# A change to a kernel

A Trainium2 kernel in raw Bass. Each change is traced through the code before it is run; then its result is given, and at the end why.

## The inputs

From the reference program:

~~~python
D_MODEL = 1024
BATCH = 1
SEQ = 1024
DEPTH = 1
DEC_BATCH = 8
DEC_SEQ = 8
PAST_LEN = 4096
PAGE_SIZE = 128
N_Q_HEADS = 8
N_KV_HEADS = 2
HEAD_DIM = 64
GQA_GROUP = N_Q_HEADS // N_KV_HEADS
WINDOW = 128
ATTN_BLOCK = WINDOW
ROPE_THETA = 10000.0
N_RET_HEADS = 4
RET_KEY_DIM = 128
RET_VAL_DIM = 256
RET_CHUNK = 128
RET_THETA = 10000.0
D_FF = ((8 * D_MODEL // 3 + 127) // 128) * 128
DEEPNORM_ALPHA = (2.0 * DEPTH) ** 0.25
DEEPNORM_BETA = (8.0 * DEPTH) ** -0.25
LN_EPS = 1e-5
GN_EPS = 1e-6
NEG_INF = -1e30
Q_W = N_Q_HEADS * HEAD_DIM
KV_W = N_KV_HEADS * HEAD_DIM
RQ_W = N_RET_HEADS * RET_KEY_DIM
RV_W = N_RET_HEADS * RET_VAL_DIM
IN_SPLITS = (Q_W, KV_W, KV_W, RQ_W, RQ_W, RV_W, RV_W, D_MODEL, D_MODEL)
VALUE_GROUPS = (2, 5)
N_IN = sum(IN_SPLITS)
kernel_name = 'hybrid_swa_sink_retention_macaron_deepnorm_step'
_drawn_inputs = setup_inputs
def setup_inputs(seed: int = 0) -> dict:
    key = jax.random.key(seed)
    ks = jax.random.split(key, 16)
    f32 = jnp.float32
    W = min(WINDOW, PAST_LEN)
    x_prompt = jax.random.normal(ks[0], (BATCH, SEQ, D_MODEL), f32)
    x_sample = jax.random.normal(ks[1], (DEC_BATCH, DEC_SEQ, D_MODEL), f32)
    cache_k = jax.random.normal(ks[2], (DEPTH, DEC_BATCH, W, N_KV_HEADS, HEAD_DIM), f32)
    cache_v = jax.random.normal(ks[3], (DEPTH, DEC_BATCH, W, N_KV_HEADS, HEAD_DIM), f32) * DEEPNORM_BETA
    state_ret = jax.random.normal(ks[4], (DEPTH, DEC_BATCH, N_RET_HEADS, RET_KEY_DIM, RET_VAL_DIM), f32) * 0.5
    ln_g = 1.0 + 0.02 * jax.random.normal(ks[5], (DEPTH, 3, D_MODEL), f32)
    ln_b = 0.02 * jax.random.normal(ks[6], (DEPTH, 3, D_MODEL), f32)
    ffn_wi = jax.random.normal(ks[7], (DEPTH, 2, D_MODEL, 2 * D_FF), f32) * (D_MODEL ** -0.5)
    ffn_wo = jax.random.normal(ks[8], (DEPTH, 2, D_FF, D_MODEL), f32) * (D_FF ** -0.5) * DEEPNORM_BETA
    col_scale = jnp.concatenate([jnp.full((w,), DEEPNORM_BETA if gi in VALUE_GROUPS else 1.0, f32) for gi, w in enumerate(IN_SPLITS)])
    w_in = jax.random.normal(ks[9], (DEPTH, D_MODEL, N_IN), f32) * (D_MODEL ** -0.5) * col_scale
    attn_sinks = jax.random.normal(ks[10], (DEPTH, N_Q_HEADS), f32)
    w_br_attn = jax.random.normal(ks[11], (DEPTH, Q_W, D_MODEL), f32) * (Q_W ** -0.5)
    w_br_ret = jax.random.normal(ks[12], (DEPTH, RV_W, D_MODEL), f32) * (RV_W ** -0.5)
    w_o = jax.random.normal(ks[13], (DEPTH, D_MODEL, D_MODEL), f32) * (D_MODEL ** -0.5) * DEEPNORM_BETA
    return {'x_prompt': x_prompt, 'x_sample': x_sample, 'cache_k': cache_k, 'cache_v': cache_v,
            'state_ret': state_ret, 'ln_g': ln_g, 'ln_b': ln_b, 'ffn_wi': ffn_wi, 'ffn_wo': ffn_wo,
            'w_in': w_in, 'attn_sinks': attn_sinks, 'w_br_attn': w_br_attn, 'w_br_ret': w_br_ret, 'w_o': w_o}
def setup_inputs(seed=0):
    import zlib
    import numpy as np
    out = dict(_drawn_inputs(seed))
    spreads = {}
    factors = {}
    for name, (base, spread) in spreads.items():
        noise = np.random.default_rng([zlib.crc32(name.encode()), seed]).standard_normal(out[name].shape)
        drawn = base * np.exp(spread * noise) if base else spread * noise
        out[name] = __import__('jax').numpy.asarray(drawn.astype(out[name].dtype))
    for name, factor in factors.items():
        out[name] = (out[name] * factor).astype(out[name].dtype)
    return out
~~~

## The kernel

This version passes the check below. Parts that the changes do not touch are left out, as marked.

~~~python
from contextlib import ExitStack
import numpy as np
import concourse.bass as bass
from concourse import mybir
F32 = mybir.dt.float32
FR = mybir.dt.float32r
ACT = mybir.ActivationFunctionType
ALU = mybir.AluOpType
AXX = mybir.AxisListType.X
P = 128
D = 1024
KT = D // P
# ... lines 13 to 18 left out
NT = (T + P - 1) // P
# ... lines 20 to 25 left out
NG = 3
TG = 3 * P
# ... lines 28 to 30 left out
RAW = 3
MSLOTS = 4
AHEAD_M = 3
NP_PHASE = 66
NPIECES = NG * NP_PHASE
# ... lines 36 to 77 left out
def build_timeline(G):
# ... lines 79 to 99 left out
    first = [("GB", f) for f in range(gates_before_attention(G))]
    gates = gates[len(first):]
    quick = [("SGB", f) for _, f in first]
    s += [first[0], quick[0], ("B", 2), ("PVQ", 3), first[1], quick[1]] + su(3, 0) + [("GN", 3), first[2], quick[2]] + su(3, 1)
    s += ([first[3], quick[3]] if last else []) + [("T", 3), first[-1], quick[-1], ("B", 3), ("KVA", 0)] + ([("KC", 0)] if last else [])
    s += [("QA", 0), ("RQ", 0), ("TRK", 0), ("RQ", 1)]
    s += [("MB", f) for _, f in first]
# ... lines 107 to 122 left out
    while gates:
# ... lines 124 to 133 left out
STAGE_PIECES = {"P": 4, "G": 1, "G2": 1, "B": 2, "GB": 1, "GA": 1, "QA": 4, "KVA": 2, "A": 1, "WO": 2}
def numbered_timeline():
    out, n = [], 0
    for G in range(NG):
        for kind, x in build_timeline(G):
            g = G + {"+": 1, "-": -1}.get(kind[-1], 0)
            out.append((kind.strip("+-"), g, x, n))
            n += STAGE_PIECES.get(kind, 0)
        assert n == (G + 1) * NP_PHASE
    return out
TIMELINE = numbered_timeline()
gate_piece = {(G, kind, x): n for kind, G, x, n in TIMELINE if kind in ("GB", "GA")}
def xt_base(v):
# ... lines 147 to 152 stand in the diff
    return block_order().index((ci, p))
def blocks_made(ci, p=None):
    return 1 + max(block_place(ci, u) for u in (range(4) if p is None else (p,)))
def block_bank(ci, p):
    if ci in EARLY:
        return E_BANKS[(2 * p + ci) % 4]
    i = LATE.index(ci)
    if p < 2:
        return L_BANKS[i] if i < 4 else p
    return L_BANKS[(5 * p + i) % 4]
def bank_freed(ci, p):
# ... lines 164 to 176 left out
def weight_op(f, g, n):
    if g == 0:
        n = {2: 3, 3: 4, 4: 2, 5: 6, 6: 5}.get(n, n)
    return 11 * (UNITS * f + g) - 6 + n
def piece_sources(w):
    def cols(src, off, width, k0, nk):
        return src.rearrange("(k p) n -> p k n", p=P)[:, k0:k0 + nk, off:off + width]
    out = [None] * NPIECES
    for G_, kind, x, n in [(G, k, x, n) for k, G, x, n in TIMELINE]:
        for i in range(STAGE_PIECES.get(kind, 0)):
# ... lines 187 to 198 left out
            elif kind == "B":
                r = x * DV + i * P
                out[n + i] = [(D, 0, w["w_br_ret"][r:r + P, :].rearrange("p (k n) -> p k n", k=1))]
            elif kind == "A":
                out[n + i] = [(256, 0, cols(w["w_br_attn"], x * 256, 256, 0, 4))]
            elif kind == "WO":
                r = (2 * x + i) * P
                out[n + i] = [(D, 0, w["w_o"][r:r + P, :].rearrange("p (k n) -> p k n", k=1))]
    return out
def raw_counts(sources):
    total, out = [0] * RAW, []
    for n in range(NPIECES):
        total[n % RAW] += 16 * (len(sources[n]) if sources[n] else 1)
        out.append(total[n % RAW])
    return out
def hybrid_layer(nc, w, c, o):
    sources = piece_sources(w)
    RAW_AT = raw_counts(sources)
    with ExitStack() as ctx:
# ... lines 218 to 245 left out
        y = at("y", 2 * K, NT * D)
        s1, q_g2, u2_h2, u1_h1, g1 = [at(n, o * K, D) for o, n in ((2, "s1"), (26, "q_g2"), (34, "u2_h2"), (30, "u1_h1"), (18, "g1"))]
        ws1, ws2 = at("ws1", 6 * K, D), at("ws2", 22 * K, D)
# ... lines 249 to 252 left out
        wa11, wa12, wa21, wa22 = [at(n, o * K, D) for o, n in ((54, "wa11"), (58, "wa12"), (70, "wa21"), (74, "wa22"))]
        u_at = (62, 78, 10)
        u_both = [at(f"u_both{i}", u_at[i] * K, 2 * D, FR) for i in range(3)]
        u_hi, u_lo = [t[:, 0:D] for t in u_both], [t[:, D:2 * D] for t in u_both]
        xs1, xs2, xd = [at(n, (86 + 2 * i) * K, 512, FR) for i, n in enumerate(("xs1", "xs2", "xd"))]
        xc_hi = [at(f"xc_hi{i}", (92 + 16 * i) * K, 4 * HALF, FR) for i in range(PRODS)]
        xc_lo = [at(f"xc_lo{i}", (100 + 16 * i) * K, 4 * HALF, FR) for i in range(PRODS)]
# ... lines 260 to 265 left out
        h_hi, h_lo, b_hi, b_lo = [[at(f"{n}{i}", (92 + 2 * j + 8 * i) * K, 512, FR) for i in range(3)]
                                  for j, n in enumerate(("h_hi", "h_lo", "b_hi", "b_lo"))]
        hsx = at("hsx", 116 * K, NJ * 2 * SR, FR)
# ... lines 269 to 271 left out
        ln_gd, ln_bd = at("ln_g_down", 116 * K, D), at("ln_b_down", 120 * K, D)
        ln_gm, ln_bm = at("ln_g_mix", 38 * K, D), at("ln_b_mix", 42 * K, D)
        top = [46 * K]
        def stack(name, cols, dt=F32):
            top[0] += cols
            return at(name, top[0] - cols, cols, dt)
# ... lines 278 to 285 left out
        orT_hi, orT_lo = stack("orT_hi", 2 * TG, FR), stack("orT_lo", 2 * TG, FR)
# ... lines 287 to 295 left out
        oaT_hi, oaT_lo = stack("oaT_hi", 4 * TG, FR), stack("oaT_lo", 4 * TG, FR)
        a1 = top[0]
        kcT, vc = stack("kcT", DB * P), stack("vc", DB * P)
        prob = stack("prob", 2 * 1024)
        probT = stack("probT", 1024)
        a1_top = top[0]
        top = [74 * K]
        mT_hi, mT_lo = stack("mT_hi", 6 * TG, FR), stack("mT_lo", 6 * TG, FR)
        top = [max(r_top, a1_top, top[0])]
        racc = stack("racc", KT * TG)
        rst = stack("rst", 5 * DV)
        ka_prev, va_prev = stack("ka_prev", P), stack("va_prev", P)
# ... lines 308 to 314 stand in the diff
        att_mask = stack("att_mask", 2 * 2 * WIN)
        att_mask_s = stack("att_mask_s", 2 * 192)
        batch_cols = stack("batch_cols", DB * SR)
        cs_att = stack("cs_att", 3 * 2 * 32)
# ... lines 319 to 324 stand in the diff
        x_loaded = [sem(f"x_loaded{t}") for t in range(NT)]
        const_loaded, squares_loaded = sem("const_loaded"), sem("squares_loaded")
        ln_affine_v = sem("ln_affine_v")
        ln_rows_down, ln_rows_mix = sem("ln_rows_down"), sem("ln_rows_mix")
        cs_loaded = sem("cs_loaded")
        xt_done, xT_hi_ready, xT_lo_ready = sem("xt_done"), sem("xT_hi_ready"), sem("xT_lo_ready")
        a_loaded = [sem(f"a_loaded{i}") for i in range(4)]
# ... lines 332 to 337 stand in the diff
            sem(n) for n in ("s1_ready", "q_ready", "c11_ready", "u3_ready", "u2_ready", "u1_ready", "c12_ready")]
        g1_ready, g2_ready, h1_ready, h2_ready = [sem(n) for n in ("g1_ready", "g2_ready", "h1_ready", "h2_ready")]
        h1_spilled, h2_spilled = sem("h1_spilled"), sem("h2_spilled")
        fs_ready, fold_done, sg_ready, hs_ready = [sem(n) for n in ("fs_ready", "fold_done", "sg_ready", "hs_ready")]
        y_spilled = [sem(f"y_spilled{t}") for t in range(NT)]
        d_loaded = [sem(f"d_loaded{i}") for i in range(3)]
        d_hi_ready, d_lo_ready, step_done, tile_out = [sem(n) for n in ("d_hi_ready", "d_lo_ready", "step_done", "tile_out")]
        tile_done = sem("tile_done")
        s_sum, s_ready, s_spilled = sem("s_sum"), sem("s_ready"), sem("s_spilled")
        t1_ready, t2_ready, t3_ready, t4_ready = [sem(n) for n in ("t1_ready", "t2_ready", "t3_ready", "t4_ready")]
        hsx_hi_ready, hsx_lo_ready, es_ready = sem("hsx_hi_ready"), sem("hsx_lo_ready"), sem("es_ready")
# ... lines 349 to 363 left out
        as_done, sm_read, nmx_ready, exp_done, p_ready = [sem(n) for n in ("as_done", "sm_read", "nmx_ready", "exp_done", "p_ready")]
        ap_done, pT_ready, av_done, oa_hi_ready, oa_lo_ready = [
            sem(n) for n in ("ap_done", "pT_ready", "av_done", "oa_hi_ready", "oa_lo_ready")]
        cache_loaded, kc_tr, kcT_ready = sem("cache_loaded"), sem("kc_tr"), sem("kcT_ready")
        m_ready, m_hi_ready, m_lo_ready = sem("m_ready"), sem("m_hi_ready"), sem("m_lo_ready")
        wo_done, wacc_done = sem("wo_done"), sem("wacc_done")
        prev_zeroed = sem("prev_zeroed")
        gs_folded = sem("gs_folded")
        low_copied, v_folded = sem("low_copied"), sem("v_folded")
        qkv_tile, rope_src = sem("qkv_tile"), sem("rope_src")
        out_stored = sem("out_stored")
# ... lines 375 to 381 stand in the diff
        def fr(ap):
            return ap.bitcast(F32)
        def y_tile(t):
            return y[0:rows_of(t), t * D:(t + 1) * D]
        def bank(b, rows=P, off=0, n=BANK):
            return ps[0:rows, b * BANK + off:b * BANK + off + n]
        def split_hi(eng, n):
# ... lines 389 to 394 stand in the diff
            eng.wait_ge(hi_ready, n + 1)
            s = n % RAW
            nc.vector.tensor_tensor(wslot(n, True), raw[:, s * D:(s + 1) * D], fr(wslot(n, False)),
                                    ALU.subtract).then_inc(lo_ready, 1)
        w_src = (wa11, wa12, ws2, wa21, ws1, wa22, ws2)
        def u_slot(g, i):
            return (PRODS * g + i) % 3
        def xc_cols(t, p):
            return t[:].rearrange("p (k c) -> p k c", k=4)[:, :, p * P:(p + 1) * P]
        def xs_cols(t, half):
            return t[:].rearrange("p (k c) -> p k c", k=4)[:, :, half * SR:(half + 1) * SR]
# ... lines 406 to 417 left out
        def wait_chunk_source(eng, i, k):
            if i == 0:
                eng.wait_ge(x11_loaded[k], 16)
            elif i == B12:
                eng.wait_ge(x12_loaded[k // 2], 16)
            elif i == 1:
                eng.wait_ge(x21_loaded, 16)
            elif i == 6:
                eng.wait_ge(x22_loaded, 16)
            else:
                eng.wait_ge(xb_sum, chunk_sum(i, k))
        def plain_sample(b, xs, s, first, last):
            both = u_both[s][:].rearrange("p (v k n) -> p k v n", v=2, k=4)
            out = bank(b).rearrange("p (v n) -> p v n", v=2)
            for k in range(4):
                ins = nc.tensor.matmul(out, xs[:, k * P:(k + 1) * P], both[:, k], start=first and k == 0, stop=last and k == 3)
# ... lines 434 to 436 left out
        def block_source(c, p):
# ... lines 438 to 440 left out
            return y[:, t * D + h * 512:t * D + (h + 1) * 512]
# ... lines 442 to 446 left out
        def loads_landed(f, t):
            per = [16 * sum(STEP_LOADS[u // KD] for u in range(n + 1) if u % 3 == t % 3) for n in (t, STEPS - 1)]
# ... lines 449 to 453 left out
        def y_half(t, half):
            return y[0:rows_of(t), t * D + half * 512:t * D + (half + 1) * 512]
# ... lines 456 to 460 left out
            return bank(b, SR, off, n), ps[SR:2 * SR, b * BANK + off:b * BANK + off + n]
        def sample_heads(dst):
            for par in range(2):
                pr = slice(par * HD, (par + 1) * HD)
                for nkv in range(HKV):
                    src = ps[pr, 2 * BANK + nkv * 256:2 * BANK + (nkv + 1) * 256]\
                        .rearrange("p (b h s t) -> p h s b t", b=DB, h=2, s=2)[:, :, par]
                    out = dst[pr, 2 * nkv * TG:(2 * nkv + 2) * TG].rearrange("p (h c) -> p h c", h=2)[:, :, 2 * P:2 * P + SR]
                    yield par, nkv, src, out.rearrange("p h (b t) -> p h b t", b=DB)
        class Pace:
# ... lines 471 to 477 stand in the diff
                ahead = AHEAD_M if first + count < NPIECES - 3 else 2
                held = count if count == 2 else 1
                self.upto(first + count + ahead - held + 1 if count != 2 else first + 2 + MSLOTS - 2)
            def stage_part(self, first, count, part):
                self.upto(first + part + MSLOTS - 1)
        block = ctx.enter_context(nc.Block())
        @block.sync
        def _(sp):
            def load_x(t, f):
                if f == 0:
# ... lines 488 to 490 left out
                sp.dma_start(y_tile(t), src).then_inc(x_loaded[t], 16)
            def load_a(f, g, b):
                if g:
                    sp.wait_ge(u_dve, weight_op(f, g - 1, (5, 10, 7, 9)[b]) if f or g > 1 else (2, 3, 4, 5)[b])
# ... lines 495 to 498 left out
                sp.dma_start(dst[:].rearrange("p (k n) -> p k n", k=4), wi[:, k0:k0 + 4, c0:c0 + 2 * P])\
                  .then_inc(a_loaded[b], 16)
            def load_step(f, t):
# ... lines 502 to 505 left out
                if t == 0:
                    sp.wait_ge(u_dve, weight_op(f, UNITS, 0))
                    sp.wait_ge(prod_done, product(f, UNITS - 1, 4))
                if t == 2:
                    sp.wait_ge(prod_done, product(f, UNITS - 1, 6))
                if t == KD:
                    sp.wait_ge(prod_done, product(f, UNITS, 0))
                if t >= 3:
                    sp.wait_ge(d_lo_ready, STEPS * f + t - 2)
                spilled = h1_spilled if blk < 2 else h2_spilled if blk == 2 else s_spilled
                sp.wait_ge(spilled, 16 * (UNITS * f + k + 1))
                sp.dma_start(h_raw[s][:], h_d[:, k, blk, :]).then_inc(d_loaded[s], 16)
                if q == 0:
                    sp.dma_start(part(b11_t3, k), even[:, 0:512]).then_inc(d_loaded[s], 16)
                elif q == 1:
                    sp.dma_start(part(b21_t4, k), odd[:, 0:512]).then_inc(d_loaded[s], 16)
                    sp.dma_start(b_raw[s][:], even[:, 512:D]).then_inc(d_loaded[s], 16)
                elif q in (2, 4):
                    sp.dma_start(b_raw[s][:], odd[:, 512:D]).then_inc(d_loaded[s], 16)
            def store_y(t):
                wait_affine(sp, 2, t)
                dst = o["y_prompt"][0, t * P:(t + 1) * P, :] if t < NT - 1 else o["y_sample"].rearrange("b t d -> (b t) d")
                sp.dma_start(dst, y_tile(t)).then_inc(y_stored, 16)
            def ffn(f):
# ... lines 530 to 532 left out
                for t in range(STEPS):
                    load_step(f, t)
                    if t == 2 * KD:
                        sp.wait_ge(h1_spilled, 16 * UNITS * (f + 1))
                        sp.wait_ge(h2_spilled, 16 * UNITS * (f + 1))
                        sp.wait_ge(s_spilled, 16 * UNITS * (f + 1))
# ... lines 539 to 542 left out
                if f:
                    for u in range(4):
                        store_y(u)
            def spill_y(t):
                wait_affine(sp, 1, t)
                sp.dma_start(y_d[0:rows_of(t), t, :], y_tile(t)).then_inc(y_spilled[t], 16)
            def load_piece(n):
                if n >= RAW:
                    sp.wait_ge(lo_ready, n - RAW + 1)
                s = n % RAW
                for width, off, src in sources[n]:
# ... lines 554 to 559 stand in the diff
                             src.rearrange("(k p) c -> p k c", p=P)).then_inc(landed, 16)
            for k in range(4):
                load_xt(x11, 0, 0, k, 1, x11_loaded[k])
            for i in range(2):
                load_xt(x12, 0, 1, 2 * i, 2, x12_loaded[i])
            load_a(0, 0, 1)
            load_xt(x21_s3, 1, 0, 0, 4, x21_loaded)
            load_xt(x22, 1, 1, 0, 4, x22_loaded)
            sp.dma_start(xst[:].rearrange("p (k c) -> p k c", k=KT),
                         w["x_sample_t"].rearrange("(k p) c -> p k c", p=P)).then_inc(xst_loaded, 16)
# ... lines 570 to 577 stand in the diff
            for b in (0, 1, 2):
                load_a(1, 0, b)
            for t in (0, 4, 1, 5, 2, 3):
                spill_y(t)
            sp.wait_ge(piece_used, NPIECES)
            load_a(1, 0, 3)
            for t in (6, 7, 8):
                spill_y(t)
            ffn(1)
            store_y(8)
            store_y(4)
            wait_affine(sp, 2, 5)
            sp.dma_start(o["y_prompt"][0, 5 * P:6 * P, 0:512], y_half(5, 0)).then_inc(y_stored, 16)
            sp.wait_ge(ln_affine, affine_count(2, 5)[1] + 1)
            sp.dma_start(o["y_prompt"][0, 5 * P:6 * P, 512:D], y_half(5, 1)).then_inc(y_stored, 16)
            sp.wait_ge(y_stored, 16 * (NT + 2))
        @block.gpsimd
        def _(pool):
# ... lines 596 to 606 left out
            def load_ln_rows(k, g_rows, b_rows, loaded):
                pool.dma_start(g_rows[:], w["ln_g"][0, k:k + 1, :].to_broadcast([P, D])).then_inc(loaded, 16)
                pool.dma_start(b_rows[:], w["ln_b"][0, k:k + 1, :].to_broadcast([P, D])).then_inc(loaded, 16)
# ... lines 610 to 634 left out
            def combos(p):
# ... lines 636 to 641 left out
                else:
                    pool.wait_ge(piece_used, NPIECES - 2)
# ... lines 644 to 647 left out
                b11, b12 = y[:, p * D:p * D + 512], y[:, (p + 4) * D:(p + 4) * D + 512]
                b21, b22 = y[:, p * D + 512:(p + 1) * D], y[:, (p + 4) * D + 512:(p + 5) * D]
# ... lines 650 to 671 left out
            def ffn(f):
# ... lines 673 to 702 left out
                if f:
# ... lines 704 to 707 left out
                    nc.gpsimd.tensor_tensor(y_half(5, 1), y_half(5, 1), ln_bd[:, 512:D], ALU.add).then_inc(ln_affine, 1)
# ... lines 709 to 711 left out
            for kind, G, x, n in TIMELINE:
# ... lines 713 to 717 left out
                elif kind == "P" and G == NG - 1 and x == 0:
                    pool.wait_ge(piece_used, n)
# ... lines 720 to 740 left out
                elif kind == "KVA" and G == NG - 1:
                    pool.wait_ge(piece_used, n)
# ... lines 743 to 763 left out
        def _(act):
# ... lines 765 to 821 left out
            def w_hi(f, g, i):
# ... lines 823 to 834 left out
                elif local == 1 and f:
                    act.wait_ge(piece_used, NPIECES - 2)
                copy(u_hi[u_slot(g, i)][:], w_src[i][:], u_hi_ready)
            def plain_hi(n):
# ... lines 839 to 843 left out
                if n == 1:
                    copy(u_hi[0][:, 512:D], wa11[:, 512:D], u_hi_ready)
# ... lines 846 to 970 left out
            pace.upto(MSLOTS + 1)
# ... lines 972 to 981 left out
            for kind, G, x, n in TIMELINE:
                g = HR * G + x
                TGn = tokens_of(G)
                k = STAGE_PIECES.get(kind, 0)
# ... lines 986 to 989 left out
                elif kind == "P":
# ... lines 991 to 994 left out
                    for t in range(3 if G < NG - 1 else 2):
                        R = rows_of(3 * G + t)
                        if G == NG - 1 and t == 1:
                            act.wait_ge(piece_used, n + 4)
# ... lines 999 to 1006 left out
                elif kind == "G2":
                    act.wait_ge(piece_used, n + 1)
# ... lines 1009 to 1039 left out
                elif kind in ("SGB", "SGA"):
                    act.wait_ge(piece_used, gate_piece[G, kind[1:], x] + 1)
# ... lines 1042 to 1115 left out
                elif kind == "A":
                    act.wait_ge(m_ready, KT * G + 2 * x + 2)
                    if x >= 3:
                        wo_n = [nn for kk, gg, xx, nn in TIMELINE if (kk, gg, xx) == ("WO", G, x - 3)][0]
                        act.wait_ge(piece_used, wo_n + 2)
# ... lines 1121 to 1136 left out
            act.wait_ge(piece_used, NPIECES)
# ... lines 1138 to 1151 left out
            act.dma_start(o["y_prompt"][0, 7 * P:8 * P, 512:D], y_half(7, 1)).then_inc(y_stored, 16)
        @block.vector
        def _(dve):
# ... lines 1155 to 1164 left out
            def xT_evac(v, t, dst_hi, dst_lo, width, col):
# ... lines 1166 to 1168 left out
                hi = fr(dst_hi[:].rearrange("p (k c) -> p k c", c=width)[:, :, col:col + R])
                lo = dst_lo[:].rearrange("p (k c) -> p k c", c=width)[:, :, col:col + R]
                ins = tt(lo, pair, hi, ALU.subtract)
# ... lines 1172 to 1175 left out
            def ln_stats(t):
                R = rows_of(t)
                for q in range(2):
                    ins = nc.vector.bn_stats(st6[0:R, 12 * t + 6 * q:12 * t + 6 * q + 6],
                                             y[0:R, t * D + 512 * q:t * D + 512 * q + 512])
# ... lines 1181 to 1203 left out
            def block_lo(ci, p):
                dve.wait_ge(xb_hi, 32 + blocks_made(ci, p))
                tt(xc_cols(xc_lo[ci], p), quad(block_bank(ci, p)), fr(xc_cols(xc_hi[ci], p)), ALU.subtract)\
# ... lines 1207 to 1213 left out
            def chunk_lo(i, k):
# ... lines 1215 to 1217 left out
                tt(chunk(xc_lo[split_at(i)], k), chunk_source(i, k), fr(chunk(xc_hi[split_at(i)], k)), ALU.subtract)\
# ... lines 1219 to 1228 left out
            def first_sample_combos():
# ... lines 1230 to 1233 left out
                tt(xs_cols(xs1, 1), x1, fr(xs_cols(xs1, 0)), ALU.subtract).then_inc(xs_dve, 1)
                tt(xs_cols(xs2, 1), x2, fr(xs_cols(xs2, 0)), ALU.subtract).then_inc(xs_dve, 1)
                dve.wait_ge(xs_act, 3)
                tt(xs_cols(xd, 1), four(xst_d, SR), fr(xs_cols(xd, 0)), ALU.subtract).then_inc(xs_dve, 1)
            def sample_combos():
# ... lines 1239 to 1243 left out
                tt(xs_cols(xs2, 1), x2, fr(xs_cols(xs2, 0)), ALU.subtract).then_inc(xs_dve, 1)
                tt(xs_cols(xs1, 1), x1, fr(xs_cols(xs1, 0)), ALU.subtract).then_inc(xs_dve, 1)
                dve.wait_ge(xs_act, 3 + 4)
                tt(xs_cols(xd, 1), dd, fr(xs_cols(xd, 0)), ALU.subtract).then_inc(xs_dve, 1)
            def w_lo(f, g, i):
# ... lines 1249 to 1254 left out
                tt(u_lo[s][:], w_src[i][:], fr(u_hi[s][:]), ALU.subtract).then_inc(u_dve, 1)
# ... lines 1256 to 1277 left out
            def step_lo(f, t):
# ... lines 1279 to 1290 left out
                tt(h_lo[s][:], h_raw[s][:], fr(h_hi[s][:]), ALU.subtract)
                tt(b_lo[s][:], step_source(q, k, s), fr(b_hi[s][:]), ALU.subtract).then_inc(d_lo_ready, 1)
# ... lines 1293 to 1297 left out
            def sample_lo(f, j0, j1):
                dve.wait_ge(hsx_hi_ready, 2 * f + (1 if j0 == 0 else 2))
                tt(hsx_cols(j0, j1, 1), hs_cols(j0, j1), fr(hsx_cols(j0, j1, 0)), ALU.subtract).then_inc(hsx_lo_ready, 1)
# ... lines 1301 to 1335 left out
            def plain_lo(n):
                dve.wait_ge(u_hi_ready, n + 1)
                if n < 2:
                    cols = slice(n * 512, (n + 1) * 512)
                    tt(u_lo[0][:, cols], wa11[:, cols], fr(u_hi[0][:, cols]), ALU.subtract).then_inc(u_dve, 1)
                else:
                    s = (n - 1) % 3
                    tt(u_lo[s][:], (wa12, wa21, wa22)[n - 2][:], fr(u_hi[s][:]), ALU.subtract).then_inc(u_dve, 1)
# ... lines 1344 to 1447 left out
            def product_evac(f, q):
                if q == 1:
                    last_y.clear()
                for i in range(4):
                    src = bank(down_bank(q, i))
                    product_done(f, q, i)
                    if q == 1:
                        dve.wait_ge(tile_out, 28 * f + 4)
                        tt(part(c11, i), part(u_sum, i), src, ALU.add).then_inc(tile_out, 1)
                    elif q in (2, 5):
# ... lines 1458 to 1465 stand in the diff
                        y_out(f, q, i, 1, 1.0, src)
                    elif q == 6:
                        y_out(f, q, i + 4, 0, 1.0, src)
                if q in (1, 4):
                    out = es_b if q == 1 else es_a
                    dve.wait_ge(es_ready, 3 * f + (1 if q == 1 else 2))
                    tt(out[:], es_a[:], bank(7), ALU.add).then_inc(es_ready, 1)
            def half_stats(t, half):
                dve.wait_ge(dve_step, last_y[t, half])
                return mark(nc.vector.bn_stats(st6[:, 12 * t + 6 * half:12 * t + 6 * half + 6], y_half(t, half)))
# ... lines 1476 to 1479 left out
                else:
                    dve.wait_ge(tile_out, 28 * f + 21 + t)
                    ln_stats(t)
            def second_half_stats(t):
                R = rows_of(t)
                link(nc.vector.bn_stats(st6[0:R, 12 * t + 6:12 * t + 12], y_half(t, 1)))
                nc.vector.bn_aggr(mv[0:R, 2 * t:2 * t + 2], st6[0:R, 12 * t:12 * t + 12]).then_inc(ln_aggr, 1)
            def sample_half_stats(f):
                t = NT - 1
                dve.wait_ge(y8_out, 2 * f + 1)
# ... lines 1490 to 1496 stand in the diff
                q, r = t // KD, t % KD
                if q >= 2 and r == 1:
                    product_evac(f, q - 1)
                if q == 4 and 4 <= r <= 7:
                    i = r - 4
                    dve.wait_ge(tile_out, 28 * f + 12)
                    y_add(i, 1, 1.0, part(u_sum, i))
                    y_add(i, 0, ALPHA, part(c11, i))
                if q == 6 and 2 <= r <= 5:
                    i = r - 2
# ... lines 1507 to 1567 left out
            pace.upto(MSLOTS)
# ... lines 1569 to 1571 left out
            pace.upto(MSLOTS + 1)
# ... lines 1573 to 1575 left out
            def fold_halves(dst, b, off, n):
                lo, hi = halves(b, off, n)
                link(nc.vector.tensor_copy(dst, lo))
# ... lines 1579 to 1595 left out
            for kind, G, x, n in TIMELINE:
# ... lines 1597 to 1599 left out
                k = STAGE_PIECES.get(kind, 0)
# ... lines 1601 to 1612 left out
                elif kind == "P":
# ... lines 1614 to 1617 left out
                    for t in range(3):
# ... lines 1619 to 1621 left out
                        else:
                            dve.wait_ge(piece_used, n + 4)
# ... lines 1624 to 1648 left out
                elif kind == "G2" and G == NG - 1:
                    dve.wait_ge(piece_used, n + 1)
# ... lines 1651 to 1722 left out
                elif kind == "T":
# ... lines 1724 to 1726 left out
                    hi = fr(orT_hi[:].rearrange("p (e c) -> p e c", e=2)[:, :, 0:TGn])
                    lo = orT_lo[:].rearrange("p (e c) -> p e c", e=2)[:, :, 0:TGn]
                    tt(lo, src, hi, ALU.subtract).then_inc(or_lo_ready, 1)
                elif kind == "B":
                    for f in range(KT):
                        if f < KT - 1:
                            dve.wait_ge(b_done, 7 * g + f + 1)
                        else:
                            dve.wait_ge(piece_used, n + 2)
# ... lines 1736 to 1749 left out
                elif kind == "KVA":
                    dve.wait_ge(piece_used, n + 2)
# ... lines 1752 to 1768 left out
                elif kind == "RQ":
                    t = x
                    R = rows_of(3 * G + t)
                    if t == 0:
                        dve.wait_ge(piece_used, n)
# ... lines 1774 to 1831 left out
                elif (kind == "AV" and x % 2 == 1) or kind == "SV":
# ... lines 1833 to 1835 left out
                    if kind == "SV":
                        for (par, nkv, src, hi), (_, _, _, lo) in zip(sample_heads(oaT_hi), sample_heads(oaT_lo)):
                            ins = tt(lo, src, fr(hi), ALU.subtract)
                        ins.then_inc(oa_lo_ready, 1)
                        continue
                    hi = fr(oaT_hi[:].rearrange("p (k c) -> p k c", k=4)[:, :, t * P:t * P + R])
                    lo = oaT_lo[:].rearrange("p (k c) -> p k c", k=4)[:, :, t * P:t * P + R]
                    tt(lo, bank(2).rearrange("p (k c) -> p k c", k=4)[:, :, 0:R], hi, ALU.subtract).then_inc(oa_lo_ready, 1)
                elif kind == "A":
                    dve.wait_ge(piece_used, n + 1)
# ... lines 1846 to 1856 left out
                    hi = fr(mT_hi[:, b:b + 2 * TG].rearrange("p (f c) -> p f c", f=2)[:, :, 0:TGn])
                    lo = mT_lo[:, b:b + 2 * TG].rearrange("p (f c) -> p f c", f=2)[:, :, 0:TGn]
                    tt(lo, src, hi, ALU.subtract).then_inc(m_lo_ready, 1)
                elif kind == "WO":
                    for q in range(6):
# ... lines 1862 to 1869 left out
                        else:
                            dve.wait_ge(piece_used, n + 2)
                        ysl = y[0:R, t * D + (q % 2) * 512:t * D + (q % 2) * 512 + 512]
# ... lines 1873 to 1891 left out
            dve.wait_ge(piece_used, NPIECES)
# ... lines 1893 to 1909 left out
            tt(y_half(7, 1), bank(LAST_BANK[7] + 1), ln_bd[:, 512:D], ALU.add).then_inc(ln_affine_v, 1)
        @block.tensor
        def _(pe):
            mm = nc.tensor.matmul
            def three(out, a_hi, a_lo, b_hi, b_lo, first, last):
                mm(out, a_hi, b_hi, start=first, stop=False)
                mm(out, a_hi, b_lo, start=False, stop=False)
                return mm(out, a_lo, b_hi, start=False, stop=last)
            def xT_pe(v, t):
# ... lines 1919 to 1923 left out
                for k in range(KT):
                    ins = nc.tensor.transpose(ps[:, base + k * P:base + k * P + R], y[0:R, t * D + k * P:t * D + (k + 1) * P],
# ... lines 1926 to 1973 left out
            def sample_combos():
# ... lines 1975 to 1977 left out
                for k in range(KT):
                    ins = nc.tensor.transpose(ps[:, 4 * BANK + k * SR:4 * BANK + (k + 1) * SR],
                                              y[0:SR, t * D + k * P:t * D + (k + 1) * P], ident[0:SR, 0:SR])
# ... lines 1981 to 2008 left out
            def sample_product(f, g, i):
                s = u_slot(g, i)
                xs, b, first, last = {0: (xs1, 6, True, False), 1: (xs2, 6, False, True),
# ... lines 2012 to 2016 left out
                for k in range(4):
                    ins = mm(out, xs[:, k * P:(k + 1) * P], both[:, k], start=first and k == 0, stop=last and k == 3)
# ... lines 2019 to 2028 left out
            def up_product(f, g, i):
# ... lines 2030 to 2055 left out
                for j in range(2):
# ... lines 2057 to 2063 left out
                    if g == 0 and i == 2 and j == 0:
                        pe.wait_ge(xs_dve, 4 * f + 4)
                        for first in range(2):
                            sample_product(f, 0, first).then_inc(prod_done, 1)
# ... lines 2068 to 2137 left out
                for i in (0, 1):
                    for t in (last, last + 1):
                        down_tile(f, 6, i, t % KD, t % 3)
                pe.wait_ge(d_lo_ready, STEPS * f + last + 3)
                for i in (0, 1):
                    down_tile(f, 6, i, KD - 1, (last + 2) % 3).then_inc(tile_done, 1)
                for t in (last, last + 1, last + 2):
                    ins = down_tile(f, 6, 2, t % KD, t % 3)
                ins.then_inc(tile_done, 1)
                for t in (last, last + 1, last + 2):
                    down_tile(f, 6, 3, t % KD, t % 3).then_inc(step_done, 1)
# ... lines 2149 to 2155 stand in the diff
                        for t in range(3):
                            R = rows_of(3 * G + t)
                            a = k * TG + t * P
                            if R == SR:
                                out, pair = bank(b0 + t, P, 0, width), xg_hi[:, a:a + 2 * SR]
                                mm(out, pair, wh[:, kk * width:(kk + 1) * width], start=k == 0, stop=False)
                                ins = mm(out, pair, wl[:, kk * width:(kk + 1) * width], start=False, stop=k == KT - 1)
                                continue
                            ins = three(bank(b0 + t, R, 0, width), xg_hi[:, a:a + R], xg_lo[:, a:a + R],
                                        wh[:, kk * width:(kk + 1) * width], wl[:, kk * width:(kk + 1) * width],
                                        k == 0, k == KT - 1)
                            if tile and k == KT - 1 and t < 2:
                                ins.then_inc(tile, 1)
# ... lines 2169 to 2175 stand in the diff
                                xg_hi[:, k * TG:k * TG + TGn], xg_lo[:, k * TG:k * TG + TGn], k == 0, k == KT - 1)
                ins.then_inc(piece_used, 1)
            for kind, G, x, n in TIMELINE:
                g = HR * G + x
                TGn = tokens_of(G)
                last_group = G == NG - 1
                if kind == "XT":
                    pe.wait_ge(m_ready, KT * (G - 1) + min(2 * x + 6, KT))
                    wait_affine(pe, 0, 3 * G + x)
                    xT_pe(3 * G + x, 3 * G + x)
                elif kind == "P":
# ... lines 2187 to 2286 left out
                elif kind == "T":
                    pe.wait_ge(gn_done, g + 1)
                    if x < HR - 1:
                        pe.wait_ge(gs_ready, g + 2)
                    elif last_group:
                        pe.wait_ge(st_ready, 2 * HR)
                    for e in range(2):
                        for t in range(3):
                            R = rows_of(3 * G + t)
                            ins = nc.tensor.transpose(bank((4 if x < HR - 1 else 6) + e, P, t * P, R), orow[0:R, t * DV + e * P:t * DV + (e + 1) * P],
# ... lines 2297 to 2303 stand in the diff
                            pe.wait_ge(qkT_ready, 2 * min(HR * (G + 1), g + 3) + f - 2)
                        if g or f >= 3:
                            pe.wait_ge(racc_done, 8 * g + max(f - 2, 0))
                        for e in range(2):
                            fs = slice(f * P, (f + 1) * P)
                            ins = three(bank([2, 0, 1][f % 3], n=TGn), wslot(n + e, False)[:, fs], wslot(n + e, True)[:, fs],
                                        orT_hi[:, e * TG:e * TG + TGn], orT_lo[:, e * TG:e * TG + TGn], e == 0, e == 1)
                        if f < KT - 1:
                            ins.then_inc(b_done, 1)
                    ins.then_inc(piece_used, 2)
# ... lines 2314 to 2421 left out
                elif kind == "SV":
# ... lines 2423 to 2426 left out
                    for par in range(2):
                        for q in range(4):
                            nkv, bh = q // 2, q % 2
                            c0 = 2 * BANK + q * P
                            rows = slice(par * HD, (par + 1) * HD)
                            mm(ps[rows, c0:c0 + P], va[0:SR, 3 * P + nkv * HD:3 * P + (nkv + 1) * HD],
                               probT[0:SR, 512 + q * P:512 + (q + 1) * P], start=True, stop=False)
                            for b4 in range(4):
                                b = bh * 4 + b4
                                ins = mm(ps[rows, c0 + b4 * 32:c0 + (b4 + 1) * 32],
                                         vc[:, b * P + nkv * HD:b * P + (nkv + 1) * HD],
# ... lines 2438 to 2444 stand in the diff
                    if x == 2:
                        pe.wait_ge(m_ready, KT * G + 2)
                    if x == 3:
                        pe.wait_ge(m_ready, KT * G + 4)
                    b0 = 0 if x % 2 == 0 else 3
                    for f2 in range(2):
                        for k in range(4):
                            cs = slice(k * 256 + f2 * P, k * 256 + (f2 + 1) * P)
                            ins = three(bank(b0 + f2, n=TGn), wslot(n, False)[:, cs], wslot(n, True)[:, cs],
# ... lines 2454 to 2460 stand in the diff
                    mb = (x % 3) * 2 * TG
                    for q in range(6):
                        t, half = q // 2, q % 2
                        R = rows_of(3 * G + t)
                        k = 24 * G + 6 * x + q
                        if 6 * x + q >= 4:
                            pe.wait_ge(wacc_done, k - 3)
                        for f2 in range(2):
                            a = mb + f2 * TG + t * P
                            ins = three(bank([2, 5, 6, 7][(6 * x + q) % 4], R), mT_hi[:, a:a + R], mT_lo[:, a:a + R],
                                        wslot(n + f2, False)[:, half * 512:(half + 1) * 512],
# ... lines 2472 to 2474 left out
                    ins.then_inc(piece_used, 2)
# ... lines 2476 to 2484 left out
def affine_count(k, t):
    mine = t in DVE_AFFINE[k]
    n = sum((u in DVE_AFFINE[q]) == mine for q in range(k + 1) for u in range(NT)
# ... lines 2488 to 2534 left out
_OUTS = [("y_prompt", (1, SEQ, D)), ("y_sample", (DB, DT, D)), ("kcp", (1, 1, WIN, HKV, HD)), ("vcp", (1, 1, WIN, HKV, HD)),
         ("rp", (1, 1, HR, DK, DV)), ("kcs", (1, DB, WIN, HKV, HD)), ("vcs", (1, DB, WIN, HKV, HD)),
         ("rs", (1, DB, HR, DK, DV))]
def kernel(**inputs):
# ... lines 2539 to 2542 left out
    for name in _INS:
        a = np.ascontiguousarray(inputs[name])
        arrays[f"in_{name}"] = a
        w[name] = nc.dram_tensor(f"in_{name}", a.shape, F32, kind="ExternalInput").ap()
    for name in ("w_in", "w_br_attn", "w_br_ret", "w_o"):
        w[name] = w[name][0]
    for name, a in (("x_prompt_t", inputs["x_prompt"]), ("x_sample_t", inputs["x_sample"])):
        a = np.ascontiguousarray(np.asarray(a).reshape(-1, D).T)
        arrays[f"in_{name}"] = a
        w[name] = nc.dram_tensor(f"in_{name}", a.shape, F32, kind="ExternalInput").ap()
# ... lines 2553 to 2557 left out
    for name, a in consts.items():
        arrays[f"c_{name}"] = a
        c[name] = nc.dram_tensor(f"c_{name}", a.shape, F32, kind="ExternalInput").ap()
    for name, shape in _OUTS:
        o[name] = nc.dram_tensor(f"out_{name}", shape, F32, kind="ExternalOutput").ap()
# ... lines 2563 to 2565 left out
~~~

## The check

Each version is built for the chip and then run in the instruction-level simulator with its race detector on. The run must end, and the outputs must be finite and agree with the reference within bounds. A version can fail by a data race, a semaphore race, a deadlock, NaN or inf, wrong values, a read of memory that it has not written, or a refusal by the build. The simulator fills memory that was never written with NaN and refuses most reads of bytes that still belong to an earlier tile.

## Change 1, to the kernel above

~~~diff
--- before.py
+++ after.py
@@ -147,6 +147,20 @@
     return 3 if v >= 3 and v % 3 == 1 else 0
 def slot_of(n):
     return n % MSLOTS
+FIRST_USE = {(kind, x, i): n + i for kind, G, x, n in TIMELINE if G == 0 for i in range(STAGE_PIECES.get(kind, 0))}
+SPLIT_IN = {n + i: FIRST_USE[kind, x, i] for kind, G, x, n in TIMELINE
+            if kind in STAGE_PIECES and n >= NP_PHASE for i in range(STAGE_PIECES[kind])}
+def stored_count(n):
+    return 16 * (n // MSLOTS + 1)
+def fetched_count(n):
+    return 16 * sum(u % MSLOTS == n % MSLOTS for u in range(NP_PHASE, n + 1))
+def x_landed(t, f):
+    pieces = 0
+    if t < MSLOTS:
+        pieces = sum(n % MSLOTS == t for n in range(NP_PHASE))
+    elif t < 2 * MSLOTS:
+        pieces = sum(n % MSLOTS == t - MSLOTS for n in range(NP_PHASE, NPIECES))
+    return 32 + f * 16 * (1 + pieces)
 def block_order():
     return [(ci, p) for kind, p in HEAD for ci in {"E": EARLY, "L": LATE, "U": ()}[kind]]
 def block_place(ci, p):
@@ -308,7 +322,7 @@
         tA, tB = stack("tA", 512), stack("tB", 512)
         sig = stack("sig", KT * TG)
         raw = stack("raw", RAW * D)
-        w_hi4, w_lo4 = stack("w_hi4", MSLOTS * D, FR), stack("w_lo4", MSLOTS * D, FR)
+        w_both4 = stack("w_both4", MSLOTS * 2 * D, FR)
         xg_hi, xg_lo = stack("xg_hi", KT * TG, FR), stack("xg_lo", KT * TG, FR)
         ret_mask = stack("ret_mask", HR * P)
         ret_mask_s = stack("ret_mask_s", HR * SR)
@@ -319,6 +333,7 @@
         cs_ret = stack("cs_ret", 3 * 2 * 64)
         h_d = nc.dram_tensor("h_spill", (P, KD, PRODS, 512), F32, kind="Internal").ap()
         y_d = nc.dram_tensor("y_spill", (P, NT, D), F32, kind="Internal").ap()
+        w_d = nc.dram_tensor("w_split", (NP_PHASE, P, 2 * D), F32, kind="Internal").ap()
         raw_loaded = [sem(f"raw_loaded{i}") for i in range(RAW)]
         hi_ready, lo_ready = sem("hi_ready"), sem("lo_ready")
         piece_used = sem("piece_used")
@@ -332,6 +347,7 @@
         xb_sum, xb_done, xb_hi, xb_lo = [sem(n) for n in ("xb_sum", "xb_done", "xb_hi", "xb_lo")]
         x11_loaded, x12_loaded, x21_loaded, x22_loaded, a11_loaded = x_loaded[0:4], x_loaded[4:6], x_loaded[6], x_loaded[7], x_loaded[8]
         xst_loaded = sem("xst_loaded")
+        piece_stored, piece_fetched = x_loaded[0:MSLOTS], x_loaded[MSLOTS:2 * MSLOTS]
         xs_done, xs_act, xs_dve = sem("xs_done"), sem("xs_act"), sem("xs_dve")
         u_hi_ready, u_dve, prod_done = sem("u_hi_ready"), sem("u_dve"), sem("prod_done")
         s1_ready, q_ready, c11_ready, u3_ready, u2_ready, u1_ready, c12_ready = [
@@ -375,7 +391,12 @@
         y_stored = sem("y_stored")
         def wslot(n, lo):
             s = slot_of(n)
-            return (w_lo4 if lo else w_hi4)[:, s * D:(s + 1) * D]
+            return w_both4[:, (2 * s + lo) * D:(2 * s + lo + 1) * D]
+        def wait_piece(eng, n):
+            if n < NP_PHASE:
+                eng.wait_ge(lo_ready, n + 1)
+            else:
+                eng.wait_ge(piece_fetched[slot_of(n)], fetched_count(n))
         def wait_affine(eng, k, t):
             mine, n = affine_count(k, t)
             eng.wait_ge(ln_affine_v if mine else ln_affine, n)
@@ -389,6 +410,7 @@
             eng.wait_ge(raw_loaded[n % RAW], RAW_AT[n])
             if n >= MSLOTS:
                 eng.wait_ge(piece_used, n - MSLOTS + 1)
+                eng.wait_ge(piece_stored[slot_of(n)], 32 + stored_count(n - MSLOTS))
             s = n % RAW
             nc.scalar.activation(wslot(n, False), raw[:, s * D:(s + 1) * D], ACT.Copy).then_inc(hi_ready, 1)
         def split_lo(eng, n):
@@ -471,7 +493,7 @@
             def __init__(self, eng, split, start):
                 self.eng, self.split, self.n = eng, split, start
             def upto(self, n):
-                while self.n < min(n, NPIECES):
+                while self.n < min(n, NP_PHASE):
                     self.split(self.eng, self.n)
                     self.n += 1
             def stage(self, first, count):
@@ -554,6 +576,17 @@
                     k, cols = src.shape[1], src.shape[2]
                     dst = raw[:, s * D:(s + 1) * D].rearrange("p (k n) -> p k n", n=width)[:, 0:k, off:off + cols]
                     sp.dma_start(dst, src).then_inc(raw_loaded[s], 16)
+            def store_piece(n):
+                s = slot_of(n)
+                sp.wait_ge(lo_ready, n + 1)
+                sp.dma_start(w_d[n], fr(w_both4[:, 2 * s * D:2 * (s + 1) * D])).then_inc(piece_stored[s], 16)
+            def fetch_piece(n):
+                s, m = slot_of(n), SPLIT_IN[n]
+                sp.wait_ge(piece_used, n - MSLOTS + 1)
+                if n - MSLOTS < NP_PHASE:
+                    sp.wait_ge(piece_stored[s], 32 + stored_count(n - MSLOTS))
+                sp.wait_ge(piece_stored[slot_of(m)], 32 + stored_count(m))
+                sp.dma_start(fr(w_both4[:, 2 * s * D:2 * (s + 1) * D]), w_d[m]).then_inc(piece_fetched[s], 16)
             def load_xt(dst, feats, toks, k0, nk, landed):
                 src = w["x_prompt_t"][feats * HALF + k0 * P:feats * HALF + (k0 + nk) * P, toks * HALF:(toks + 1) * HALF]
                 sp.dma_start(dst[:, k0 * HALF:(k0 + nk) * HALF].rearrange("p (k c) -> p k c", k=nk),
@@ -570,8 +603,13 @@
             load_a(0, 0, 2)
             load_a(0, 0, 3)
             ffn(0)
-            for n in range(RAW, NPIECES):
+            for n in range(RAW, NP_PHASE):
                 load_piece(n)
+                store_piece(n - RAW)
+            for n in range(NP_PHASE - RAW, NP_PHASE):
+                store_piece(n)
+            for n in range(NP_PHASE, NPIECES):
+                fetch_piece(n)
             sp.wait_ge(st_stored, 16 * HR)
             sp.wait_ge(out_stored, 16 * (2 + HR + 2 + 2 * DB))
             sp.wait_ge(m_ready, KT * NG)
@@ -1458,8 +1496,8 @@
                         dve.wait_ge(tile_out, 28 * f + 4 * q)
                         tt(part(u_sum, i), part(u_sum, i), src, ALU.add).then_inc(tile_out, 1)
                     elif q == 3:
-                        dve.wait_ge(x_loaded[i], 32 + 16 * f)
-                        dve.wait_ge(x_loaded[i + 4], 32 + 16 * f)
+                        dve.wait_ge(x_loaded[i], x_landed(i, f))
+                        dve.wait_ge(x_loaded[i + 4], x_landed(i + 4, f))
                         y_add(i, 1, ALPHA, src)
                         y_out(f, q, i + 4, 1, ALPHA, src)
                     elif q == 4:
@@ -1490,7 +1528,7 @@
                 mark(nc.vector.bn_stats(st6[0:SR, 12 * t:12 * t + 6], y_half(t, 0)))
             def sample_out(f, half):
                 t = NT - 1
-                dve.wait_ge(x_loaded[t], 32 + 16 * f)
+                dve.wait_ge(x_loaded[t], x_landed(t, f))
                 dve.wait_ge(fold8_done, 2 * f + half + 1)
                 stt(y_half(t, half), y_half(t, half), ALPHA, bank(7, SR), ALU.mult, ALU.add).then_inc(y8_out, 1)
             def step_extras(f, t):
@@ -2149,7 +2187,7 @@
             ffn(0)
             def token_major(n, npieces, kper, width, b0, G, first=0, tile=None):
                 for i in range(first, first + npieces):
-                    pe.wait_ge(lo_ready, n + i + 1 - first)
+                    wait_piece(pe, n + i - first)
                     wh, wl = wslot(n + i - first, False), wslot(n + i - first, True)
                     for kk in range(kper):
                         k = i * kper + kk
@@ -2169,7 +2207,7 @@
                     ins.then_inc(piece_used, 1)
             def gate(n, b, G):
                 TGn = tokens_of(G)
-                pe.wait_ge(lo_ready, n + 1)
+                wait_piece(pe, n)
                 wh, wl = wslot(n, False), wslot(n, True)
                 for k in range(KT):
                     ins = three(bank(b, n=TGn), wh[:, k * P:(k + 1) * P], wl[:, k * P:(k + 1) * P],
@@ -2297,7 +2335,8 @@
                                                       ident[0:R, 0:R])
                     ins.then_inc(t_done, 1)
                 elif kind == "B":
-                    pe.wait_ge(lo_ready, n + 2)
+                    wait_piece(pe, n)
+                    wait_piece(pe, n + 1)
                     pe.wait_ge(or_lo_ready, g + 1)
                     for f in range(KT):
                         if f in (1, 2):
@@ -2438,7 +2477,7 @@
                                          probT[:, q * P + b4 * 32:q * P + (b4 + 1) * 32], start=False, stop=(b4 == 3))
                     ins.then_inc(av_done, 1)
                 elif kind == "A":
-                    pe.wait_ge(lo_ready, n + 1)
+                    wait_piece(pe, n)
                     if x == 0:
                         pe.wait_ge(oa_lo_ready, 3 * G + 3)
                         pe.wait_ge(pT_ready, 6 * G + (6 if not last_group else 5))
@@ -2454,7 +2493,8 @@
                                         oaT_hi[:, k * TG:k * TG + TGn], oaT_lo[:, k * TG:k * TG + TGn], k == 0, k == 3)
                     ins.then_inc(piece_used, 1)
                 elif kind == "WO":
-                    pe.wait_ge(lo_ready, n + 2)
+                    wait_piece(pe, n)
+                    wait_piece(pe, n + 1)
                     pe.wait_ge(m_lo_ready, 4 * G + x + 1)
                     if x == 0:
                         pe.wait_ge(sig_done, 16 * (G + 1))
~~~

### Trace

1. The diff, hunk by hunk.
- Tables `FIRST_USE`, `SPLIT_IN`, `stored_count`, `fetched_count`, `x_landed`: piece numbers and semaphore totals.
- `w_hi4`/`w_lo4` become one `w_both4` of `MSLOTS * 2 * D`.
- New DRAM tensor `w_d` of 66 pieces by `(P, 2 * D)`.
- `piece_stored` is `x_loaded[0:4]` and `piece_fetched` is `x_loaded[4:8]`, with no new semaphores.
- `wslot` is re-addressed, and `wait_piece` is added.
- `split_hi` gains a wait on `piece_stored`, and `Pace.upto` is capped at `NP_PHASE`.
- SP gains `store_piece` and `fetch_piece`, and its main loop changes.
- Vector waits on `x_loaded` become `x_landed(...)`.
- The tensor engine's `lo_ready` waits become `wait_piece` in `token_major`, `gate`, `B`, `A` and `WO`.

2. Layout. `wslot(n, lo)` gives columns `(2s+lo)*1024` to `(2s+lo+1)*1024`. For slot 0, hi is 0..1023 and lo 1024..2047; for slot 3, hi is 6144..7167 and lo 7168..8191. The tensor has 4*2*1024 = 8192 columns, equal to the old pair, so the stack does not grow. A store or fetch moves `2*s*D : 2*(s+1)*D`, which is 2048 columns, matching `w_d[n]`. Both sides are F32 through `fr`, so the SP queue does no cast. The Trainium skill's DMA page ties casts to the GpSimd queue, and this change needs none.

3. Tables. The timeline asserts 66 pieces per group, so group 0 owns 0..65. `SPLIT_IN` maps each later `(kind, x, i)` to group 0's number. Could a gate be `GB` in one group and `GA` in another? The printed `first` only moves leading `("GB", f)` entries earlier and leaves their names alone. The code that makes `gates` is left out; nothing printed contradicts the keys.

4. Values on the shared semaphores before the pieces. `load_xt(x11, ..., x11_loaded[k])` gives `x_loaded[0..3]` 16 each. The two `x12` loads give `x_loaded[4]` and `[5]` 16. `x21_loaded` is `x_loaded[6]` and `x22_loaded` is `x_loaded[7]`, 16 each. `load_x(t, 0)` adds 16 to each by `.then_inc(x_loaded[t], 16)`. The old Vector wait `32 + 16 * f` agrees: every one of the eight stands at 32 after the first feed-forward.

5. Group 0 stores. `store_piece(0)` waits `lo_ready >= 1`, then raises `x_loaded[0]` from 32 to 48. `split_hi(4)` waits `32 + stored_count(0)` = 48 and `piece_used >= 1`, so slot 0 is rewritten only after the store read it. Middle: `split_hi(34)`, slot 2, waits 32 + `stored_count(30)` = 32 + 16*8 = 160, the value after stores 2, 6, ..., 30. Last: `split_hi(65)`, slot 1, waits on piece 61, 32 + 16*16 = 288. Two stores on one semaphore are never both in flight, because store n+4 needs `lo_ready` of n+5, which needs that ACT wait. This closes.

6. Does SP block itself? Iteration 3 is `load_piece(3)`, waiting `lo_ready >= 1`, then `store_piece(0)`, waiting the same. Iteration 65 loads 65 and stores 62. The following three stores need `lo_ready` 64, 65, 66, whose raw loads were already issued. ACT at piece n needs store n-4, issued in iteration n-1 ahead of load n. No cycle appears.

7. Fetch side. `fetch_piece(66)` has s = 2. It waits `piece_used >= 63`, then `piece_stored[2] >= 32 + stored_count(62)` = 32 + 256 = 288, so piece 62 is both used and stored. Its source wait, with m from group 0, includes the 32 as well. The overwrite of slot 2 is ordered after the old readers, and the `w_d` read after its write.

8. The consumer side. Question: does the tensor engine wait for this fetch to land? `wait_piece(pe, 66)` does `eng.wait_ge(piece_fetched[2], fetched_count(66))`. `fetched_count(66)` is 16 times the number of u in 66..66 with u % 4 == 2, that is 16. `piece_fetched[2]` is `x_loaded[6]`, at 32 from step 4. The formula carries no 32, unlike every `piece_stored` wait, which is written `32 + stored_count(...)`. The first fetch lifts the semaphore from 32 to 48, while the wait asks for 16.

9. Further trips by hand. Piece 67: `x_loaded[7]` stands at 32, wait 16. Piece 68: `x_loaded[4]`, 32 against 16. Piece 70, slot 2: wait 32, still met with no fetch landed. Piece 74: wait 48, met by the landing of fetch 66 alone. Last, piece 197, slot 1: u = 69, 73, ..., 197 gives 33 fetches and a wait of 528; the semaphore is at 528 after 31 of them. Each wait is therefore two fetches short.

10. Could another wait order the read after the fetch? Fetch 66 starts once `piece_used` reaches 63, so pieces 64 and 65 may be read while it flies. The tensor engine's route to piece 66 has `m_ready` and affine waits in `XT`, neither raised by this DMA. Some lines of its `P` branch are left out. The old ordering came through `lo_ready`, and `upto` now stops at 66, so `lo_ready` carries nothing about later pieces. SP increments `piece_fetched` only on landing, and the printed consumer of that increment is `wait_piece`. The Trainium skill's DMA page says data is known landed only when the completion semaphore has its full count; here that count is 48 and is not waited for.

11. Consequence. For piece 66 the matmuls of `token_major` read `w_both4` columns 4096..6143 while the DMA writes them, with nothing between the two. On some schedules they would read piece 62's split weights; then values would also be wrong. The bytes were written earlier, so an uninitialised read is not the form taken.

12. The remaining waits. `x_landed(0, 1)` = 32 + 16*(1 + 17) = 320: 17 stores of slot 0 plus one reload. `x_landed(4, 1)` = 32 + 16*(1 + 33) = 576, 33 fetches of slot 0. `x_landed(8, 1)` = 48. These totals agree with all increments. `sp.wait_ge(piece_used, NPIECES)` no longer implies that the last fetches landed, a smaller result of the same gap.

13. Weighing. No build refusal or cycle was found, and the store side closes. The missing 32 in the fetched wait leaves the DMA write of slot 2 and the tensor read of piece 66 unordered on every schedule. The values on the semaphores themselves rise in a fixed order, so a semaphore race is less direct. The forecast is a data race on `w_both4` at the start of group 1, ahead of any value comparison.

Verdict before the run: it fails with a data race (chance of passing: 3 in 100).

### Result

The version failed with a data race.

~~~text
RaceCondition: Single-core race (core 0)
READ(w_both4) without proper synchronization with prior op WRITE(w_both4) that updates x_loaded6 to 48, but this READ only waited on x_loaded6 >= 32. The prior op is SDMA packets on HWDGE queue of SP (qSPDynamicHW) engines 0,1,2,3,4,5,6,7,8,9,10,11,12,13,14,15 (#357 on engine 0).
Prior Instruction I-739 :  SP DMACopy wait:S[x_loaded0]>=48 out=[dt.float32@w_both4_set+4096:[[8192, 128], [1, 2048]]] in=[dt.float32@w_split_set:[[2048, 128], [1, 2048]]] queue=qSPDynamicHW mode=Copy oob_is_err=True cce_op=AluOpType.bypass single_packet=False ant_dge_precooked=True  update:S[x_loaded6]+=16
Current Instruction I-14767 :  PE Matmult wait:S[x_loaded6]>=16 out=[dt.float32@ps_set:[[4096, 128], [1, 512]]] in=[dt.float32r@w_both4_set+4096:[[8192, 128], [1, 512]], dt.float32r@xg_hi_set:[[3072, 128], [1, 128]]] start_tensor_calc=True stop_tensor_calc=False tile_size=(128, 128) tile_position=(0, 0) 
~~~

## Trying a fix

Step 8 found this fault: fetch 66 (Prior Instruction) raises x_loaded6 from 32 to 48, but the Matmult reading w_both4 from column 4096 waits only for 16. `wait_piece` needs the missing 32; the printed `piece_stored` waits and `x_landed` already carry it.

~~~diff
--- before.py
+++ after.py
@@ -397,5 +397,5 @@
                 eng.wait_ge(lo_ready, n + 1)
             else:
-                eng.wait_ge(piece_fetched[slot_of(n)], fetched_count(n))
+                eng.wait_ge(piece_fetched[slot_of(n)], 32 + fetched_count(n))
         def wait_affine(eng, k, t):
             mine, n = affine_count(k, t)
~~~

Piece 66 now waits for 48 and piece 197 for 32 + 528 = 560, each the full count of its own fetch. A later fetch into a slot waits for `piece_used`, hence after this wait, so no cycle appears. The end total 576 in `x_landed(4, 1)` still includes the reload. The remaining risk is a left-out `lo_ready` wait beyond 66 or a key of `SPLIT_IN`, likely sound; a pass is expected. Chance of passing: 86 in 100.

The patched version passed the check.

The pass confirms that each later piece's tensor read now waits for the full count of its own fetch; the patched version was not run on a chip. The patch cures the fault and gives up nothing of the change: group 0's split pieces are still stored and fetched. The forecast's worry about a `lo_ready` wait beyond 66 guessed at left-out lines, and the run reached its end. No other printed place needs mending.

## Why change 1 failed

The deciding rule is the message's: a wait that the starting count already meets orders nothing behind the new increments. The Trainium skill's page on DMA says likewise that data is known landed only at the full completion count. Before the change, `lo_ready` covered these pieces; `upto` now stops at `NP_PHASE`. A chip would be harmed too: the tensor engine could read piece 62's weights, or a half-written slot (not run).

The trace in hindsight. The forecast was right, and step 8 decided it. Recounted, the sums of steps 9 and 12 hold. One sentence of step 13 is too strong, without changing the forecast: in the failing version piece 66 could be consumed before fetch 66 had landed, so fetch 70 could be in flight on `x_loaded[6]` beside it, and the values there need not rise in a fixed order. Step 10 names `wait_piece` as the printed consumer of the fetch increments; the Vector waits on `x_landed(t, 1)` for `t` from 4 to 7 count them too, as step 12 does, but do not order the tensor engine's reads. Steps 3 and 10 leaned on left-out lines (the code that makes `gates`, part of the tensor engine's `P` branch); the message settles step 10, and the later pass shows no fault from step 3. The smaller gap named in step 12, last fetches not implied by `piece_used`, is gone in the patched version, since each consumer's wait now needs its own fetch.

To carry over. When a change reuses a semaphore that already holds a count, check that every wait for the new increments includes that starting value; here the stored waits had the 32 and the fetched wait did not.
